# A change to a kernel

A Trainium2 kernel in raw Bass. Each change is traced through the code before it is run; then its result is given, and at the end why.

## The inputs

From the reference program:

~~~python
D_MODEL = 1024
BATCH = 1
SEQ = 1024
DEPTH = 2
GRID_W = 64
CTX_LEN = 256
MLA_HEADS = 8
MLA_NOPE = 64
MLA_ROPE = 32
MLA_V = 64
MLA_QK = MLA_NOPE + MLA_ROPE
MLA_WIDTH = MLA_HEADS * MLA_V
Q_RANK = 256
KV_RANK = 128
SC_WIDTH = 256
SC_K = 3
CF_WIDTH = 256
CF_K = 31
D_MIX = MLA_WIDTH + SC_WIDTH + CF_WIDTH
IN_SPLITS = (Q_RANK, KV_RANK, MLA_ROPE, MLA_WIDTH, SC_WIDTH, SC_WIDTH, SC_WIDTH, SC_WIDTH, 2 * CF_WIDTH, CF_WIDTH)
D_IN = Q_RANK + KV_RANK + MLA_ROPE + MLA_WIDTH + 4 * SC_WIDTH + 3 * CF_WIDTH
ROPE_THETA = 10000.0
Q_BLOCK = 128
EPS = 1e-6
LN_EPS = 1e-5
DEPTH_2 = 1
N_MOD = 6
ADA_SCALE = 0.5
DN_ALPHA = (2 * DEPTH_2) ** 0.25
DN_BETA = (8 * DEPTH_2) ** -0.25
SSD_HEADS = 8
SSD_HEAD_DIM = 64
SSD_INNER = SSD_HEADS * SSD_HEAD_DIM
SSD_GROUPS = 2
SSD_STATE = 128
SSD_CONV = 3
SSD_CHUNK = 128
SSD_XBC = SSD_INNER + 2 * SSD_GROUPS * SSD_STATE
RWKV_HEADS = 4
RWKV_HEAD_DIM = 64
RWKV_WIDTH = RWKV_HEADS * RWKV_HEAD_DIM
RWKV_DECAY_LORA = 64
GLA_HEADS = 4
def setup_inputs(seed=0):
    out = dict(first_inputs(seed))
    for name, value in second_inputs(seed + 1).items():
        if name != "x":
            out[name + "_2"] = value
    return out
def setup_inputs(seed=0):
    import zlib
    import numpy as np
    out = dict(_drawn_inputs(seed))
    spreads = {}
    factors = {'ctx': 3.96,
     'q_norm_w': 8.0,
     'kv_norm_w': 6.849,
     'q_head_norm_w': 8.0,
     'k_head_norm_w': 8.0,
     'cf_conv_b': 5.34,
     'cf_ln_w': 6.617,
     'cf_ln_b': 7.927,
     'cf_pw_b': 4.92,
     'ctx_2': 5.488,
     'c_ctx_2': 6.443,
     'ssd_conv_b_2': 23.3,
     'ssd_dt_bias_2': 81.76,
     'ssd_a_log_2': 2.678,
     'ssd_d_2': 38.528,
     'ssd_norm_w_2': 13.641,
     'rwkv_w2_2': 8.0,
     'rwkv_a0_2': 8.0,
     'rwkv_a2_2': 4.832,
     'rwkv_kk_2': 25.874,
     'rwkv_ka_2': 4.675,
     'rwkv_rk_2': 4.234,
     'rwkv_lnx_w_2': 36.89,
     'rwkv_lnx_b_2': 200.0,
     'gla_gu_2': 5.805,
     'gla_gb_2': 4.408,
     'gla_norm_w_2': 29.616,
     'ln2_b_2': 2.804}
    for name, (base, spread) in spreads.items():
        noise = np.random.default_rng([zlib.crc32(name.encode()), seed]).standard_normal(out[name].shape)
        drawn = base * np.exp(spread * noise) if base else spread * noise
        out[name] = jnp.asarray(drawn.astype(out[name].dtype))
    for name, factor in factors.items():
        out[name] = (out[name] * factor).astype(out[name].dtype)
    return out
~~~

## The kernel

This version passes the check below. Parts that the changes do not touch are left out, as marked.

~~~python
from contextlib import ExitStack, nullcontext
import numpy as np
import concourse.bass as bass
from concourse import mybir
F32 = mybir.dt.float32
U32 = mybir.dt.uint32
I32 = mybir.dt.int32
ALU = mybir.AluOpType
ACT = mybir.ActivationFunctionType
AX = mybir.AxisListType
P = 128
NCTX = 256
NX = 1024
# ... lines 14 to 16 left out
KT = D // P
# ... lines 18 to 22 left out
CO = 16
XO = 288
# ... lines 25 to 28 left out
XR, HR, ST, WB, WORK, VEC = 0, 10240, 20480, 24576, 24576, 49200
# ... lines 30 to 34 left out
def host_constants():
    parts, at, n = [], {}, 0
    def put(name, a):
        nonlocal n
        a = np.asarray(a, np.float32)
        full = np.zeros((P, a.shape[1]), np.float32)
        full[:a.shape[0]] = a
        parts.append(full)
        at[name] = (n, a.shape[1])
        n += a.shape[1]
# ... lines 45 to 52 left out
    half = lambda m: np.concatenate([m[:64, :64], m[:64, :64]], 0)
    put("id64", half(r == c))
    levels = {}
    for s in (1, 2, 4, 8, 16, 32):
# ... lines 57 to 59 left out
        if s > 1:
            put(f"lvu{s}", levels["lvu", s])
            put(f"lvl{s}", levels["lvl", s])
    put("lv1", np.concatenate([levels["lvu", 1], levels["lvl", 1], levels["lvu", 1]], 1))
    put("rm", np.concatenate([half(r < c), half(r > c), half(r < c)], 1))
    put("rpf", np.concatenate([half(r < c), half(r <= c), half(r <= c)], 1))
    put("rpb", np.concatenate([half(r > c), half(r >= c), half(r >= c)], 1))
    for name, C, scale in (("r", RCH, -np.exp(-0.5)), ("g", GCH, 1.0)):
        b = (r // C) == (c // C)
        if name == "g":
            put(name + "le", b & (r <= c))
            put(name + "ge", b & (r >= c))
        lo, hi = r % C < C // 2, r % C >= C // 2
        put(name + "cf", scale * ((b & (r <= c)) * 1.0 - (b & lo)))
        put(name + "cb", scale * ((b & (r >= c)) * 1.0 - (b & hi)))
# ... lines 75 to 82 stand in the diff
    put("turn", np.stack([TURN, np.cumsum(room) - room, room], 1))
    put("ip", r)
    put("four", r % 32 == c[:, :32])
    tpos = np.arange(NX)
    inv = 10000.0 ** (-np.arange(8, dtype=np.float32) / 8)
    ang = np.concatenate([(tpos // GRIDW)[:, None] * inv, (tpos % GRIDW)[:, None] * inv], 1).astype(np.float32)
    put("cos", np.cos(ang).reshape(8, P, 16).transpose(1, 0, 2).reshape(P, 128))
    put("sin", np.sin(ang).reshape(8, P, 16).transpose(1, 0, 2).reshape(P, 128))
    return np.concatenate(parts, 1), at
# ... lines 92 to 99 left out
    at, n = {}, 0
    for name, a, l in COLUMNS:
        at[name] = n
# ... lines 103 to 115 left out
    def of(self, *scope):
        return Points(self, scope)
class Points:
    def __init__(self, count, scope):
        self.count, self.scope, self.mine = count, scope, 0
    def hit(self, *name):
        c = self.count
        c.n += 1
        self.mine = c.n
        if name:
            c.known[self.scope + name] = c.n
        return c.sem
    def note(self, *name):
        self.count.known[self.scope + name] = self.mine
    def has(self, *name):
        return self.scope + name in self.count.known
    def at(self, *name):
        c = self.count
        return c.sem, (1 if c.dry else c.known[self.scope + name])
    def own(self):
        return self.count.sem, self.mine or max(self.count.n, 1)
# ... lines 137 to 143 left out
    def hit(self, *name):
        i, r = self.n % len(self.sems), self.n // len(self.sems)
        self.n += 1
        self.known[name] = (i, 16 * (r + 1))
        return self.sems[i]
    def at(self, *name):
        i, v = (0, 16) if self.dry else self.known[name]
        return self.sems[i], v
# ... lines 152 to 168 left out
def weave(*lanes):
    lanes = list(lanes)
# ... lines 171 to 174 left out
def staged(*lanes):
    lanes, t = sorted(lanes, key=lambda x: x[0]), 0
# ... lines 177 to 194 left out
        ps = ctx.enter_context(nc.psum_tensor("banks", [P, 8 * 512], F32))
# ... lines 196 to 209 left out
def program(nc, A, B, out, ar, ps, sems, known, pe, dve, act, pool, sp):
# ... lines 211 to 230 left out
    def bank(b, n=512, p=P):
# ... lines 232 to 235 left out
    def cm(name, rows=P):
        o, n = cat[name]
        return ar[0:rows, CONST + o:CONST + o + n]
# ... lines 239 to 247 left out
    X = reg(XR, 10240).rearrange("p (k t) -> p k t", k=KT)
    H = reg(HR, 10240).rearrange("p (k t) -> p k t", k=KT)
# ... lines 250 to 336 left out
    class tokens:
        def __init__(self, S, src, blocks):
            self.S, self.src, self.blocks = S, src, blocks
        def load(self, e):
            for t0, n in self.blocks:
                ld.turn(e)
                e.dma_start(X[:, :, t0:t0 + n], self.src[:, :, t0:t0 + n]).then_inc(ld.hit(self.S, t0), 16)
# ... lines 344 to 346 left out
        def __init__(self, sq, rs, mean, banks, opened=None, per_lane=0):
# ... lines 348 to 360 left out
    class normed:
        def __init__(self, S, src, dst, centre, eps, acol, scol, block, room, there, columns=lambda e: None, quick=False):
# ... lines 363 to 375 left out
        def bank_free(self, e):
            if self.q >= 2:
                e.wait_ge(*VC.of(*self.room.lanes[self.q - 2].name()).at("var"))
# ... lines 379 to 408 left out
        def vector(self, e):
# ... lines 410 to 425 left out
            if self.before:
                e.wait_ge(*VC.of(*self.before.name()).at("scaled", KT - 1))
# ... lines 428 to 433 left out
            for k in range(KT):
                e.tensor_tensor(self.part(self.dst, k), self.part(self.base, k), rs, ALU.mult).then_inc(Vn.hit("scaled", k), 1)
            yield
        def square(self, e, Vn, Sn, k):
# ... lines 438 to 441 left out
            last = self.room.before(self, k)
            if last:
                e.wait_ge(*TC.of(*last[0].name()).at("sq", last[1]))
            e.activation(self.sq[k][:, 0:self.n], self.part(self.base, k), ACT.Square).then_inc(Sn.hit("sq", k), 1)
        def scalar(self, e):
# ... lines 447 to 465 left out
            for k in range(KT):
                e.wait_ge(*Vn.at("scaled", k))
# ... lines 468 to 498 left out
    class project:
        def __init__(self, S, plan, src, norms, after, fine=None):
# ... lines 501 to 512 left out
        def step(self, n):
# ... lines 514 to 630 left out
    class preparation:
# ... lines 632 to 665 left out
        def setup_sync(self, e):
            S, l = self.S, self.l
            Tn, Vn, Sn, Gn = points(S)
            e.wait_ge(*VC.of(*self.final.name()).at("scaled", KT - 1))
# ... lines 670 to 683 left out
            for q in self.stored("kv") + self.stored("q"):
                e.wait_ge(*st.at(self.into.S, "st", q))
            load(self.sqa[:, 0:2, self.c0:T], u1[0:256, self.c0:T].rearrange("(k p) t -> p k t", p=P), "cq")
            load(self.sqa[:, 2, :], u1[256:384, :], "ckv")
            for q in self.stored("krt"):
                e.wait_ge(*st.at(self.into.S, "st", q))
# ... lines 690 to 725 left out
        def gpsimd(self, e):
            if self.last:
                for t0, n in TB3[1:]:
                    self.kept_after((t0, n))(e, KT - 1)
                    st.turn(e)
                    e.dma_start(B["x_d"][:, t0:t0 + n].rearrange("(k p) t -> p k t", p=P), X[:, :, t0:t0 + n]).then_inc(st.hit(self.S, "x", t0), 16)
# ... lines 732 to 875 left out
            e.tensor_tensor(qt_, qt_, hs.unsqueeze(2).broadcast_to([P, HN, QK]), ALU.mult).then_inc(Vn.hit("scaled", n), 1)
# ... lines 877 to 898 left out
    class first_into:
# ... lines 900 to 917 left out
        def jobs(self):
            l, last = self.l, self.last
# ... lines 920 to 936 left out
            strips("sc", None), strips("si", None), strips("sb", None)
# ... lines 938 to 945 left out
        def convolutions(self, e):
            l, last, cbuf = self.l, self.last, self.cbuf
            Vn = VC.of(self.S)
            ready = lambda name: SC.of(self.S).at("out", self.plan.ends[name])
            lo, hi = (XO, XO + NX) if last else (CO, XO + NX)
# ... lines 951 to 1052 left out
    class conv_end:
# ... lines 1054 to 1065 left out
        def vector(self, e):
            Tn, Vn, Sn, Gn = points(self.S)
            made = lambda *name: SC.of(self.IN).at("out", self.plan.ends[name])
            lo, hi, z, gc, cbuf = self.lo, self.hi, self.z, self.c_gate, self.cbuf
# ... lines 1070 to 1090 left out
                    e.tensor_tensor(z[ft][:, t0:t0 + n], z[ft][:, t0:t0 + n], rs, ALU.mult).then_inc(Vn.hit("scaled", si, ft), 1)
# ... lines 1092 to 1096 left out
        def gates(self, e):
            Tn, Vn, Sn, Gn = points(self.S)
            made = lambda *name: SC.of(self.IN).at("out", self.plan.ends[name])
            lo, hi, z, gc = self.lo, self.hi, self.z, self.c_gate
# ... lines 1101 to 1167 left out
    def attention(l, last):
        S = f"att{l}"
        Tn, Vn, Sn, Gn = points(S)
        KTt = reg(WORK, 10240, 96).rearrange("p (h t) -> p h t", h=HN)
        V = reg(WORK + 10240, 5120).rearrange("p (j n) -> p j n", j=NT)
# ... lines 1173 to 1193 left out
        def before(n, q, step=1):
# ... lines 1195 to 1318 left out
        def core_scalar(e):
# ... lines 1320 to 1324 left out
            for n in range(N):
                c = mx[n % 8]
                e.wait_ge(*Vn.at("max", n))
                for q, j0, jn in parts(n):
                    if before(n, q, 2) is not None:
                        e.wait_ge(*Tn.at("turn", before(n, q, 2), q))
                    e.activation(pr[n % 2][:, P * j0:P * (j0 + jn)], bank(q)[:, 0:P * jn], ACT.Exp, bias=c[:, 3:4], scale=-1.0, accum_out=c[:, 4 + q:5 + q]).then_inc(Sn.hit("exp", n, q), 1)
# ... lines 1332 to 1356 left out
    h4 = lambda a: a.rearrange("p (h n) -> p h n", h=4)
# ... lines 1358 to 1373 left out
        def of(self, *use):
            return self.banks[self.uses.index(use) % len(self.banks)]
# ... lines 1376 to 1383 left out
    def mixers():
        ssd, gla = "ssd", "gla"
        al = Bump(0)
        xs = al(5120).rearrange("p (j n) -> p j n", j=NT)
        bt = al(2560).rearrange("p (j n) -> p j n", j=NT)
        Y = al(4096).rearrange("p (j n) -> p j n", j=8)
# ... lines 1390 to 1394 left out
        before = al.o
# ... lines 1396 to 1402 left out
        al = Bump(before)
        gd, gu, gb_, gtmp = al(1280), al(128), [al(128), al(128)], al(2560)
        al = Bump(CB)
        sets = [dict(acs=al(128), q=al(128), k=al(128), kT=al(128), qx=al(512), kx=al(512), sc=al(512), st=al(256), ds=al(256)) for _ in range(2)]
        assert al.o <= CB + 4 * PW
        al = Bump(CB)
        gend = [dict(a=al(256), b=al(256), t=al(256), s=al(4)) for _ in range(2)]
        al = Bump(CB + 8 * PW)
# ... lines 1411 to 1423 left out
        def hb(a, d, ti, full=True):
# ... lines 1425 to 1482 left out
        def prepare_vector(e):
# ... lines 1484 to 1526 left out
            e.memset(Y, 0.0).then_inc(Vn.hit(), 1)
# ... lines 1528 to 1539 left out
        def prepare_scalar(e):
# ... lines 1541 to 1545 left out
            e.activation(gtmp, gtmp, ACT.Exp).then_inc(Sn.hit("gsoft"), 1)
            e.wait_ge(*Vn.at("soft"))
            e.activation(la, la, ACT.Exp).then_inc(Sn.hit("soft"), 1)
            e.wait_ge(*ld.at(ssd, "alg"))
            e.activation(alg, alg, ACT.Exp).then_inc(Sn.hit("alg"), 1)
# ... lines 1551 to 1558 left out
            e.activation(ea, ps[:, 0:320], ACT.Exp).then_inc(Sn.hit(), 1)
            e.activation(ed, ps[:, 512:832], ACT.Exp).then_inc(Sn.hit(), 1)
            e.activation(et_, ps[:, 1024:1184], ACT.Exp).then_inc(Sn.hit("decays"), 1)
            e.wait_ge(*Tn.at("sums"))
            e.activation(GS, bank(7)[:, 0:160], ACT.Exp).then_inc(Sn.hit("sums"), 1)
# ... lines 1564 to 1568 left out
        class states:
            def vector(self, e):
                Tn, Vn, Sn, Gn = points(ssd)
                prep = VC.of("prep")
                def entering(n):
                    step, d = items[n]
                    if n >= 2:
                        e.wait_ge(*Tn.at("in", n - 2))
                    e.tensor_tensor(h8(xer[n % 2]), h8(xs[:, order[d][step], :]), hb(dte, d, order[d][step]), ALU.mult).then_inc(Vn.hit("x", n), 1)
                entering(0)
                for n, (step, d) in enumerate(items):
# ... lines 1580 to 1591 left out
                    if n in offs:
# ... lines 1593 to 1595 left out
                        e.tensor_tensor(Y[:, ti - 2, :], Y[:, ti - 2, :], yo, ALU.add).then_inc(Vn.hit("Y", ti, d), 1)
# ... lines 1597 to 1617 left out
        class chunks32:
# ... lines 1619 to 1627 left out
            def tensor(self, e):
# ... lines 1629 to 1633 left out
                op.then_inc(Tn.hit("cum"), 1)
# ... lines 1635 to 1642 left out
                if self.want:
# ... lines 1644 to 1647 left out
                    op.then_inc(Tn.hit("sc"), 1)
# ... lines 1649 to 1666 left out
            def vector(self, e):
                n, d, ti, b = self.n, self.d, self.ti, self.b
                Tn, Vn, Sn, Gn = points("scan", n)
                e.wait_ge(*Tn.at("cum"))
# ... lines 1671 to 1685 left out
                if self.want:
                    e.tensor_tensor(b["sc"].rearrange("p (h n) -> p h n", h=4), self.B.rearrange("p (h n) -> p h n", h=4), cm("gle" if d == 0 else "gge").unsqueeze(1).broadcast_to([P, 4, P]), ALU.mult).then_inc(Vn.hit("sct"), 1)
# ... lines 1688 to 1704 left out
            def scalar(self, e):
# ... lines 1706 to 1713 left out
                e.activation(b["q"], b["acs"], ACT.Exp).then_inc(Sn.hit("eq"), 1)
                e.activation(b["k"], b["acs"], ACT.Exp, scale=-1.0).then_inc(Sn.hit("ek"), 1)
# ... lines 1716 to 1731 left out
        class inside:
# ... lines 1733 to 1735 left out
            def last(self, c, name):
                return c.of("inside", self.r - 1).at(*name)
            def tensor(self, e):
                r, ti = self.r, self.ti
                Tn, Vn, Sn, Gn = points("inside", r)
                def products(g):
                    e.wait_ge(*Vn.at("m", 2 * g + 1))
                    if r and not g:
                        e.wait_ge(*self.last(VC, ("sum",)))
# ... lines 1745 to 1749 left out
                if r:
                    e.wait_ge(*self.last(SC, ("exp", 3)))
# ... lines 1752 to 1770 left out
            def vector(self, e):
# ... lines 1772 to 1774 left out
                if r:
                    e.wait_ge(*self.last(VC, ("m", 3)))
# ... lines 1777 to 1781 left out
                if r:
                    e.wait_ge(*self.last(TC, ("yh", 1)))
                for d in range(2):
                    e.tensor_tensor(h8(xde[d]), h8(xs[:, ti, :]), hb(dtt, d, ti, False), ALU.mult).then_inc(Vn.hit(), 1)
                for u in range(4):
                    e.wait_ge(*Sn.at("exp", u))
                    e.tensor_tensor(h4(md[u]), h4(md[u]), gm[u].unsqueeze(1).broadcast_to([P, 4, P]), ALU.mult).then_inc(Vn.hit("m", u), 1)
# ... lines 1789 to 1792 left out
                e.tensor_tensor(Y[:, ti - 2, :], Y[:, ti - 2, :], self.y, ALU.add).then_inc(Vn.hit("sum"), 1)
                yield
            def scalar(self, e):
                r, ti = self.r, self.ti
                Tn, Vn, Sn, Gn = points("inside", r)
                def wide(u):
# ... lines 1799 to 1801 left out
                    elif r:
                        e.wait_ge(*self.last(TC, ("seg", u + 2)))
                    for h in range(4):
                        lac = 16 * ti + 8 * d + 4 * g + h
                        e.activation(lh[u % 2][:, P * h:P * h + P], masks[d][1], ACT.Copy, scale=la[:, lac:lac + 1]).then_inc(Sn.hit("lh", u), 1)
                wide(0)
                yield
                for u in range(4):
# ... lines 1810 to 1812 left out
                    if r:
                        e.wait_ge(*self.last(TC, ("yh", u // 2)))
                    e.activation(md[u], self.seg, ACT.Exp).then_inc(Sn.hit("exp", u), 1)
                    yield
        class ssd_end:
            def __init__(self, r):
                self.r, self.ti, self.b = r, inner[r], end_of[r % 2]
            def vector(self, e):
# ... lines 1821 to 1825 left out
                for d in range(2):
                    if VC.of(ssd).has("Y", ti, d):
                        e.wait_ge(*VC.of(ssd).at("Y", ti, d))
                e.wait_ge(*VC.of("inside", r).at("sum"))
                e.wait_ge(*Vn.own())
                e.tensor_tensor(b["y"], b["y"], Y[:, ti - 2, :], ALU.add).then_inc(Vn.hit(), 1)
# ... lines 1832 to 1841 left out
            def scalar(self, e):
# ... lines 1843 to 1845 left out
                for g in range(2):
                    e.activation(Y[:, ti - 2, 256 * g:256 * g + 256], b["y"][:, 256 * g:256 * g + 256], ACT.Square, accum_out=b["s"][:, g:g + 1]).then_inc(Sn.hit("square", r), 1)
# ... lines 1848 to 1852 left out
                for g in range(2):
                    e.activation(b["y"][:, 256 * g:256 * g + 256], b["y"][:, 256 * g:256 * g + 256], ACT.Copy, scale=b["s"][:, g:g + 1]).then_inc(Sn.hit("y", r), 1)
# ... lines 1855 to 1858 left out
                for k in range(4):
                    e.activation(b["t"][:, P * k:P * k + P], bank(r % 2)[:, P * k:P * k + P], ACT.Copy, scale=col("ssd_norm_w", k)).then_inc(Sn.hit("out", r), 1)
# ... lines 1861 to 1873 left out
        class gla_end:
            def __init__(self, r):
                self.r, self.ti, self.b = r, inner[r], gend[r % 2]
            def vector(self, e):
# ... lines 1878 to 1886 left out
                e.tensor_reduce(b["s"], h4(b["b"]), AX.X, ALU.add).then_inc(Vn.hit(), 1)
# ... lines 1888 to 1896 left out
                e.tensor_tensor(h4(b["a"]), h4(b["a"]), b["s"].unsqueeze(2).broadcast_to([P, 4, 64]), ALU.mult).then_inc(Vn.hit("y", r), 1)
                yield
            def scalar(self, e):
# ... lines 1900 to 1908 left out
                for k in range(2):
                    e.activation(b["t"][:, P * k:P * k + P], bank(4 + r % 2)[:, P * k:P * k + P], ACT.Copy, scale=col("gla_norm_w", k)).then_inc(Sn.hit("out", r), 1)
# ... lines 1911 to 1943 left out
    def rwkv():
        al = Bump(0)
        RK = al(10240).rearrange("p (j n) -> p j n", j=NT)
# ... lines 1947 to 1953 stand in the diff
        mark = al.o
        mix = "rwkv"
        heads = lambda a: a.rearrange("p (g n) -> p g n", n=64)
        met = []
        for ti in (ti for step in zip(*order) for ti in step):
            if ti not in met:
                met.append(ti)
        def scan_sync(e):
# ... lines 1962 to 1968 left out
            for i, (nm, dst) in enumerate((("w2", w2), ("a2", a2))):
                load(lo_[i], B["lo_d"][P * i:P * i + P, :], "lo", i)
# ... lines 1971 to 1978 left out
        def there(e, n, *parameters):
            for i in parameters if n < 2 else ():
                e.wait_ge(*ld.at(mix, "row", i))
            step, d = items[n]
            if next(i for i, (s_, f) in enumerate(items) if order[f][s_] == order[d][step]) == n:
                e.wait_ge(*ld.at(mix, "tile", order[d][step]))
        al.o = mark
        z3 = lambda a: a.rearrange("p (g v) -> p g v", g=2)
        h64 = lambda a: a.rearrange("p (h n) -> p h n", n=64)
        both4 = lambda nm: cm(nm).unsqueeze(1).broadcast_to([P, 4, 64])
        LEVELS = (2, 4, 8, 16, 32)
        PERIOD, LONG = 7, 18
        half = [slice(0, 64), slice(64, 128)]
        items = [(step, d) for step in range(NT) for d in range(2)]
        wanted = lambda step, d: order[d][step] >= 2
        class lane:
            def __init__(self, i):
                self.la2, self.kd, self.bb, self.acs, self.ep, self.em, self.ex = (al(n) for n in (512, 256, 256, 256, 256, 256, 256))
                self.sg, self.aa = self.la2[:, 0:256], self.la2[:, 256:512]
                self.al_, self.be, self.ka, self.rh = (al(256) for _ in range(4))
                self.tr = al(1024)
                self.aT, self.bT, self.kT, self.rT = (self.tr[:, 256 * j:256 * j + 256].rearrange("p (g t) -> p g t", g=2) for j in range(4))
                self.AB, self.BQ = al(512), al(768)
                self.AN = self.AB[:, 256:512]
                self.BT, self.QK_, self.QB = (self.BQ[:, 256 * j:256 * j + 256] for j in range(3))
                self.TTN, self.XX = al(512), al(256)
                self.TT_, self.TN = self.TTN[:, 0:256], self.TTN[:, 256:512]
# ... lines 2006 to 2012 stand in the diff
                    give = self.sl.give
                    give("lo", n), give("cum", n), give("tr", n, 0), give("tr", n, 1)
                    for q in range(2):
# ... lines 2016 to 2021 left out
        lanes = [lane(i) for i in range(3)]
        def grams(b, want):
            return [((b.bT, b.aT), (b.aT, b.bT)), ((b.kT, b.aT), (b.kT, b.rT), (b.bT, b.rT)) if want else ((b.kT, b.aT),)]
        def pre_tensor(e, n):
            Tn, Vn, Sn, Gn = points("rwkv_scan")
            step, d = items[n]
            b, f, hp, ti, want = lanes[n % 3], d == 0, half[d], order[d][step], wanted(step, d)
            sl, tok, v = b.sl, slice(P * ti, P * ti + P), V[:, ti, :]
            o = sl.of("lo", n)
            sl.free(e, Vn, Sn, "lo", n)
            if n == 0:
                for name in (("lo", 0), ("lo", 1), ("w2",), ("a2",)):
# ... lines 2034 to 2036 left out
            op.then_inc(Tn.hit("lo", n), 1)
            yield
            yield
            o = sl.of("cum", n)
            sl.free(e, Vn, Sn, "cum", n)
# ... lines 2042 to 2048 stand in the diff
            for q, pair in enumerate(((b.al_, b.be), (b.ka, b.rh) if want else (b.ka,))):
                o = sl.of("tr", n, q)
                sl.free(e, Vn, Sn, "tr", n, q)
# ... lines 2052 to 2057 left out
            for gi, grp in enumerate(grams(b, want)):
                e.wait_ge(*Sn.at("free", "tr", n, gi))
                for pa in range(2):
                    sl.free(e, Vn, Sn, "gram", n, gi, pa)
                for q, (lhs, rhs) in enumerate(grp):
                    for g in range(2):
                        for c in range(2):
                            for pa in range(2):
                                o = P * q + 64 * g
                                op = e.matmul(sl.of("gram", n, gi, pa)[half[c], o:o + 64], lhs[half[pa], g, half[c]], rhs[half[pa], g, half[c]], start=True, stop=True)
# ... lines 2068 to 2110 left out
            for h in range(4):
                hs_ = slice(64 * h, 64 * h + 64)
                for c, tp in enumerate(half):
                    op = e.matmul(sl.of("wt", n, c)[tp, 256 + 64 * h:320 + 64 * h], b.TT_[tp, hs_], b.X1[tp, hs_], start=True, stop=True)
            op.then_inc(Tn.hit("ub", n), 1)
            yield
        def pre_vector(e, n):
            Tn, Vn, Sn, Gn = points("rwkv_scan")
            step, d = items[n]
            b, f, ti, want = lanes[n % 3], d == 0, order[d][step], wanted(step, d)
            sl, r, k, kk = b.sl, R[:, ti, :], K[:, ti, :], KK[:, ti, :]
            there(e, n, *((0, 1, 5) if f else (2, 3)))
            e.wait_ge(*Tn.at("lo", n))
            if n >= 3 and wanted(*items[n - 3]):
                e.wait_ge(*Gn.at("q1", n - 3))
            e.tensor_tensor(b.la2, sl.of("lo", n), rows[:, 512 * d:512 * d + 512], ALU.add).then_inc(Vn.hit("free", "lo", n), 1)
# ... lines 2127 to 2129 left out
            e.scalar_tensor_tensor(b.kd, b.aa, 1.0, rb[5], ALU.subtract, ALU.mult).then_inc(Vn.hit(), 1)
            e.tensor_tensor(b.bb, kk, b.aa, ALU.mult).then_inc(Vn.hit(), 1)
            e.wait_ge(*Vn.own())
# ... lines 2133 to 2138 stand in the diff
            e.wait_ge(*Sn.at("ex", n))
            e.tensor_tensor(b.al_, kk, b.ex, ALU.mult).then_inc(Vn.hit(), 1)
            e.tensor_tensor(b.be, b.bb, b.em, ALU.mult).then_inc(Vn.hit("tr", n, 0), 1)
            e.tensor_tensor(b.ka, b.kd, b.em, ALU.mult).then_inc(Vn.hit("tr", n, 1), 1)
            if want:
                e.tensor_tensor(b.rh, r, b.ep, ALU.mult).then_inc(Vn.hit("tr", n, 1), 1)
# ... lines 2145 to 2153 stand in the diff
                dst = (b.AB, b.BQ)[gi][:, 0:256 * w_].rearrange("p (q g two n) -> p two q g n", q=w_, g=2, two=2)
                o_, nc_ = cat[("rm", "rpf" if f else "rpb")[gi]]
                o_ = CONST + o_ + (64 if gi == 0 and not f else 0)
                msk = ar[:, o_:o_ + 64 * w_].rearrange("p (q n) -> p q n", q=w_).unsqueeze(2).broadcast_to([P, w_, 2, 64])
                e.wait_ge(*Tn.at("gram", n, gi))
                for pa in range(2):
                    e.tensor_tensor(dst[:, pa], sl.of("gram", n, gi, pa)[:, 0:P * w_].rearrange("p (q g n) -> p q g n", q=w_, g=2), msk, ALU.mult).then_inc(Vn.hit("free", "gram", n, gi, pa), 1)
                if gi == 0:
# ... lines 2162 to 2166 left out
                    e.tensor_tensor(h64(b.TTN), cm("id64").unsqueeze(1).broadcast_to([P, 8, 64]), h64(b.TTN), ALU.subtract).then_inc(Vn.hit("tt", n, 0), 1)
                yield
            for li, s_ in enumerate(LEVELS):
# ... lines 2170 to 2172 left out
                e.tensor_tensor(b.TTN[:, 0:w_], b.TTN[:, 0:w_], sl.of("tt", n, s_)[:, 0:w_], ALU.subtract).then_inc(Vn.hit("free", "tt", n, s_), 1)
                Vn.note("tt", n, li + 1)
                yield
            yield
        def pre_scalar(e, n):
            Tn, Vn, Sn, Gn = points("rwkv_scan")
            step, d = items[n]
            b, ti, want = lanes[n % 3], order[d][step], wanted(step, d)
            sl = b.sl
            e.wait_ge(*Vn.at("free", "lo", n))
            e.activation(b.la2, b.la2, ACT.Sigmoid).then_inc(Sn.hit("sig", n), 1)
            yield
            yield
# ... lines 2186 to 2194 stand in the diff
            yield
            if n >= 3:
                e.wait_ge(*Tn.at("end", n - 3))
            for q in range(2):
                w_ = 512 if want or q == 0 else 256
                e.wait_ge(*Tn.at("tr", n, q))
                e.activation(b.tr[:, 512 * q:512 * q + w_], sl.of("tr", n, q)[:, 0:w_], ACT.Copy).then_inc(Sn.hit("free", "tr", n, q), 1)
# ... lines 2202 to 2204 left out
            for li, s_ in enumerate(LEVELS):
                e.wait_ge(*Tn.at("x", n, li))
                e.activation(b.XX, sl.of("x", n, s_)[:, 0:256], ACT.Copy).then_inc(Sn.hit("free", "x", n, s_), 1)
                yield
                if s_ == 2:
                    e.wait_ge(*Tn.at("x1", n))
                    e.activation(b.X1, sl.of("x1", n)[:, 0:256], ACT.Copy).then_inc(Sn.hit("free", "x1", n), 1)
                yield
            e.wait_ge(*Tn.at("ub", n))
            for c, tp in enumerate(half):
                e.activation(b.WTv[:, :, tp], sl.of("wt", n, c)[:, 0:P].rearrange("p (g t) -> p g t", g=2), ACT.Copy, scale=-1.0).then_inc(Sn.hit("turned", n, c), 1)
            for c, tp in enumerate(half):
                e.activation(b.UB[tp, :], sl.of("wt", n, c)[tp, 256:512], ACT.Copy, scale=-1.0).then_inc(Sn.hit("free", "wt", n, c), 1)
            yield
        def pre_gpsimd(e, n):
            Tn, Vn, Sn, Gn = points("rwkv_scan")
            step, d = items[n]
# ... lines 2222 to 2230 left out
            if want:
                if n >= 3 and wanted(*items[n - 3]):
                    e.wait_ge(*Vn.at("bonus", n - 3))
                e.tensor_tensor(b.q1, R[:, ti, :], b.kd, ALU.mult).then_inc(Gn.hit(), 1)
                e.wait_ge(*Gn.own())
                e.tensor_tensor(b.q1, b.q1, rb[6], ALU.mult).then_inc(Gn.hit("q1", n), 1)
# ... lines 2237 to 2246 left out
                if li < 3:
                    masked(li + 2)
                yield
# ... lines 2250 to 2257 stand in the diff
        chains = [chain(0), chain(1)]
        last_chunk = lambda step, ci: step == NT - 1 and ci == 1
        def chain_tensor(e, n):
            Tn, Vn, Sn, Gn = points("rwkv_scan")
            step, d = items[n]
            b, s, ti, want = lanes[n % 3], chains[d], order[d][step], wanted(step, d)
            v, o = V[:, ti, :], s.bank
            yield
# ... lines 2266 to 2276 stand in the diff
                if not last_chunk(step, ci):
                    for g in range(2):
                        for first, (lhs, rhs) in enumerate(((b.ka, v), (b.be, s.U))):
                            for pa in range(2):
                                h = 2 * g + pa
                                hs_ = slice(64 * h, 64 * h + 64)
                                op = e.matmul(o[half[pa], 256 + 64 * g:320 + 64 * g], lhs[tp, hs_], rhs[tp, hs_], start=not first, stop=bool(first))
                    op.then_inc(Tn.hit("dz", n, ci), 1)
# ... lines 2285 to 2293 stand in the diff
                            for tp in half:
                                op = e.matmul(o[tp, hs_], lhs[tp, hs_], rhs[tp, hs_], start=False, stop=lhs is b.QB and h % 2 == 1)
                op.then_inc(Tn.hit("end", n), 1)
            else:
                Tn.note("end", n)
            yield
        def chain_vector(e, n):
            Tn, Vn, Sn, Gn = points("rwkv_scan")
# ... lines 2302 to 2315 stand in the diff
                e.wait_ge(*Tn.at("u", n, ci))
                e.wait_ge(*Sn.at("free", "wt", n, 1))
                e.tensor_tensor(s.U[tp, :], s.bank[tp, 0:256], b.UB[tp, :], ALU.add).then_inc(Vn.hit("u", n, ci), 1)
                yield
                if not last_chunk(step, ci):
# ... lines 2321 to 2332 stand in the diff
                if there < n:
                    e.wait_ge(*Vn.at("chain_end", there))
                e.tensor_tensor(Y[:, ti - 2, :], Y[:, ti - 2, :], s.bank[:, 0:256], ALU.add).then_inc(Vn.hit("chain_end", n), 1)
# ... lines 2336 to 2338 left out
            return lanes_ + [(PERIOD * n + LONG, then(n)) for n in range(len(items))] if then else lanes_
        def clear(e):
            Tn, Vn, Sn, Gn = points("rwkv_scan")
# ... lines 2342 to 2348 stand in the diff
        staged(*stages(lambda n: pre_tensor(pe, n), lambda n: chain_tensor(pe, n)))
        staged(*stages(lambda n: pre_vector(dve, n), lambda n: chain_vector(dve, n)))
        staged(*stages(lambda n: pre_scalar(act, n)))
        staged(*stages(lambda n: pre_gpsimd(pool, n)))
        gate()
        al.o = mark
# ... lines 2355 to 2360 left out
        each = lambda a: a.unsqueeze(2).broadcast_to([P, 16, 64])
        row4 = lambda a: a.unsqueeze(1).broadcast_to([P, 4, 256])
        by4 = lambda a: a.rearrange("p (j n) -> p j n", j=4)
# ... lines 2364 to 2369 stand in the diff
                e.wait_ge(*Vn.own())
                e.tensor_scalar(mean[i], mean[i], 1.0 / 64, None, ALU.mult).then_inc(Vn.hit(), 1)
                e.wait_ge(*Vn.own())
                e.tensor_tensor(heads(t1[i]), y, each(mean[i]), ALU.subtract).then_inc(Vn.hit("sub", i), 1)
            for i in range(2):
                v, bonus = V[:, 4 * i + 2:4 * i + 6, :].rearrange("p j (h n) -> p j h n", n=64), BS[:, 16 * i + 8:16 * i + 24].rearrange("p (j h) -> p j h", j=4)
                e.wait_ge(*Sn.at("sq", i))
                e.tensor_reduce(root[i], heads(sq[i]), AX.X, ALU.add).then_inc(Vn.hit(), 1)
                e.wait_ge(*Vn.own())
                e.tensor_scalar(root[i], root[i], 1.0 / 64, 64e-5, ALU.mult, ALU.add).then_inc(Vn.hit("var", i), 1)
                e.tensor_tensor(t2[i].rearrange("p (j h n) -> p j h n", j=4, n=64), v, bonus.unsqueeze(3).broadcast_to([P, 4, 4, 64]), ALU.mult).then_inc(Vn.hit(), 1)
# ... lines 2381 to 2429 left out
    def moe_sparse(m2):
# ... lines 2431 to 2436 left out
        al = Bump(6144 * SLOTS)
# ... lines 2438 to 2442 left out
        al = Bump(20480)
# ... lines 2444 to 2451 left out
        zt = al(1024)
        cnt, nbk, inc, start = al(64), al(64), al(64), al(64)
        big, over = al(512), al(512)
        here, room, key, above, placed, who = al(64), al(64), al(64), al(64), al(P), al(64)
# ... lines 2456 to 2464 left out
        both = ps[:, 512:1536]
# ... lines 2466 to 2478 left out
        def route_sync(e):
# ... lines 2480 to 2489 left out
            e.dma_start(r_d[1].rearrange("(a p) n -> p a n", p=P), zt.unsqueeze(1).broadcast_to([P, NR // P, D])).then_inc(ld.hit("route", "zr1"), 16)
# ... lines 2491 to 2546 left out
        def route_vector(e):
# ... lines 2548 to 2551 left out
            e.memset(zt, 0.0).then_inc(Vn.hit("zero"), 1)
            e.memset(ini, 0.0).then_inc(Vn.hit(), 1)
            for i in range(4):
                e.wait_ge(*Vn.own())
                e.tensor_scalar(s1[:, 2:3], cm("ip"), float(NX + P * i), None, ALU.add).then_inc(Vn.hit(), 1)
# ... lines 2557 to 2564 left out
            for ti in range(8):
                e.wait_ge(*Vn.own())
                e.tensor_scalar(s1[:, 0:1], cm("ip"), 128.0 * ti, None, ALU.add).then_inc(Vn.hit(), 1)
# ... lines 2568 to 2618 left out
            e.scalar_tensor_tensor(key[0:64, :], cnt[0:64, :], 64.0, cm("iota", 64), ALU.mult, ALU.subtract).then_inc(Vn.hit(), 1)
            e.scalar_tensor_tensor(kc[0:64, 1:2], kc[0:64, 0:1], 64.0, cm("ip", 64), ALU.mult, ALU.subtract).then_inc(Vn.hit(), 1)
            e.wait_ge(*Vn.own())
            e.tensor_scalar(above[0:64, :], key[0:64, :], kc[0:64, 1:2], None, ALU.is_lt).then_inc(Vn.hit("above"), 1)
# ... lines 2623 to 2625 left out
            e.tensor_reduce(share, t8(CW), AX.X, ALU.add).then_inc(Vn.hit(), 1)
            e.wait_ge(*Tn.at("order"))
            e.scalar_tensor_tensor(who[0:64, :], rank, turn[:, 0:1], cm("iota", 64), ALU.is_equal, ALU.mult).then_inc(Vn.hit(), 1)
# ... lines 2629 to 2631 left out
            e.tensor_reduce(word[0:64, 0:1], who[0:64, :], AX.X, ALU.add).then_inc(Vn.hit(), 1)
# ... lines 2633 to 2641 left out
            e.tensor_tensor(big.rearrange("p (e j) -> p e j", j=8), cnt.unsqueeze(2).broadcast_to([P, 64, 8]), cm("thr").unsqueeze(1).broadcast_to([P, 64, 8]), ALU.is_gt).then_inc(Vn.hit(), 1)
            e.wait_ge(*Vn.own())
            e.tensor_reduce(nbk, big.rearrange("p (e j) -> p e j", j=8), AX.X, ALU.add).then_inc(Vn.hit(), 1)
# ... lines 2645 to 2649 left out
            e.tensor_scalar(here, inc, cm("ip"), None, ALU.is_le).then_inc(Vn.hit(), 1)
# ... lines 2651 to 2664 left out
            def slots_of(ti):
                cs, ks = slice(64 * ti, 64 * ti + 64), slice(8 * ti, 8 * ti + 8)
                e.wait_ge(*Vn.own())
                e.tensor_tensor(eq, cm("iota").unsqueeze(1).broadcast_to([P, 8, 64]), IDX[:, ks].unsqueeze(2).broadcast_to([P, 8, 64]), ALU.is_equal).then_inc(Vn.hit(), 1)
# ... lines 2669 to 2671 left out
                e.tensor_reduce(DK[:, ks], bg, AX.X, ALU.add).then_inc(Vn.hit(), 1)
# ... lines 2673 to 2677 left out
                e.tensor_reduce(PR[:, ks, 1], bg, AX.X, ALU.add).then_inc(Vn.hit(), 1)
# ... lines 2679 to 2686 left out
            e.tensor_reduce(word[:, 1:2], here, AX.X, ALU.add).then_inc(Vn.hit(), 1)
# ... lines 2688 to 2695 left out
        def route_gpsimd(e):
# ... lines 2697 to 2702 left out
            e.dma_start(h_d[NX:NR, :].rearrange("(a p) n -> p a n", p=P), zt.unsqueeze(1).broadcast_to([P, 4, D])).then_inc(st.hit("route", "zh"), 16)
            st.turn(e)
            e.dma_start(r_d[0][NX:NR, :].rearrange("(a p) n -> p a n", p=P), zt.unsqueeze(1).broadcast_to([P, 4, D])).then_inc(st.hit("route", "zr"), 16)
# ... lines 2706 to 2756 left out
        def shared_scalar(e):
            Tn, Vn, Sn, Gn = points("shared")
            def rows_out(kind, ti):
# ... lines 2760 to 2765 left out
                e.activation((stg if kind == "H" else xst)[ti % 2], both, ACT.Copy, scale=1.0 if kind == "H" else ALPHA).then_inc(Sn.hit("turned", n), 1)
# ... lines 2767 to 2781 left out
        def shared_vector(e):
            Tn, Vn, Sn, Gn = points("shared")
            for q in range(9):
# ... lines 2785 to 2789 left out
                if q:
# ... lines 2791 to 2796 left out
                    e.wait_ge(*Sn.at("turned", turn_at["X", p]))
# ... lines 2798 to 2802 left out
        al = Bump(mark)
# ... lines 2804 to 2811 left out
        class blocks:
# ... lines 2813 to 2828 left out
            def sync(self, e):
                S, ld = self.S, self.ld
                Tn, Vn, Sn, Gn = self.points()
                for i in range(self.n):
                    if i >= SLOTS:
                        e.wait_ge(*Tn.at("down", self.last[i - SLOTS]))
# ... lines 2835 to 2837 left out
            def gpsimd(self, e):
                S, q0, q1, st = self.S, self.q0, self.q1, self.st
# ... lines 2840 to 2861 left out
            def tensor(self, e):
                S, q0, q1, ld, st = self.S, self.q0, self.q1, self.ld, self.st
# ... lines 2864 to 2911 left out
            def vector(self, e):
                S, q0, q1, st = self.S, self.q0, self.q1, self.st
# ... lines 2914 to 2936 left out
            def scalar(self, e):
                S, q0, q1 = self.S, self.q0, self.q1
# ... lines 2939 to 3013 left out
        def end_vector(e):
# ... lines 3015 to 3027 left out
            def last(i):
# ... lines 3029 to 3048 left out
    def beginning():
        mod = modulation("layer0mod", A["w_mod"][0], "bmod0", "c", "cc", 3072, 32768, 3, mod_view(0, 24), first_columns(0))
        tok = tokens("tokens", A["tokens"], TB3)
        first = first_into(0, False, "layer0mod", tok.there, lambda e, i: None, room_wide())
# ... lines 3053 to 3063 left out
    def first_to_second(ended):
        mod = modulation("layer1mod", A["w_mod"][1], "bmod1", "c", "cc", 3072, 32768, 3, mod_view(1, 24), first_columns(1))
        outp = out_project("layer0out", A["w_out"][0], TB3, mod_view(0, 24), ended.columns)
        first = first_into(1, True, "layer1mod", outp.there, outp.done, room_plain())
        first.prep.kept_after = outp.there
# ... lines 3069 to 3083 left out
        for g, at, of in ((0, 0, 8), (2, 8, 32)):
# ... lines 3085 to 3087 left out
    class mixing:
# ... lines 3089 to 3114 left out
        def vector(self, e):
# ... lines 3116 to 3124 left out
            e.tensor_tensor(cc_[:, 9:18], cc_[:, 9:18], mu(3), ALU.subtract).then_inc(Vn.hit("own"), 1)
            def mix(n):
                i, a, o = self.ORDER[n], self.strips[n], self.outs[n % 3]
                mc = [reg(cols["mu"] + 9 * j + i, 1) for j in range(4)]
                first, grid = a[:, CO:CO + NCTX], a[:, XO:XO + NX]
# ... lines 3130 to 3248 left out
    def second_to_third(ended):
# ... lines 3250 to 3272 left out
        into = project("in2", plan, H, [n0, n1, n2], outp.done)
# ... lines 3274 to 3286 left out
        def convolve(e):
            Tn, Vn, Sn, Gn = points("in2")
            cw, lo, hi = cols["xcw"], CO, XO + NX
# ... lines 3290 to 3302 left out
        def activated(e):
            Tn, Vn, Sn, Gn = points("in2")
            lo, hi = CO, XO + NX
# ... lines 3306 to 3321 left out
    def third_out():
# ... lines 3323 to 3342 left out
        lanes = lambda f: [(1 + 8 * i, f(ln[i])) for i in range(4)] + [(14 + 8 * i, f(n3[i])) for i in range(4)]
# ... lines 3344 to 3389 left out
~~~

## The check

Each version is built for the chip and then run in the instruction-level simulator with its race detector on. The run must end, and the outputs must be finite and agree with the reference within bounds. A version can fail by a data race, a semaphore race, a deadlock, NaN or inf, wrong values, a read of memory that it has not written, or a refusal by the build. The simulator fills memory that was never written with NaN and refuses most reads of bytes that still belong to an earlier tile.

## Change 1, to the kernel above

~~~diff
--- before.py
+++ after.py
@@ -75,8 +75,13 @@
         nch = P // C
         cc = np.arange(nch)[None, :]
         inb = (r // C) == cc
-        put(name + "sf", scale * np.concatenate([(inb & hi) * 1.0, (inb & lo) * 1.0], 1))
-        put(name + "sb", scale * np.concatenate([(inb & lo) * 1.0, (inb & hi) * 1.0], 1))
+        for key, first, last in (("sf", lo, hi), ("sb", hi, lo)):
+            a, z = (inb & first) * 1.0, (inb & last) * 1.0
+            if name == "r":
+                u, w = (0, 1) if key == "sf" else (1, 0)
+                put("r" + key, scale * np.stack([z[:, w], a[:, u], z[:, u] + a[:, w]], 1))
+            else:
+                put("g" + key, scale * np.concatenate([z, a], 1))
     put("iota", np.broadcast_to(c[:, :64], (P, 64)))
     put("thr", np.broadcast_to(128.0 * c[:, :8], (P, 8)))
     room = np.array([CAPS[rank] for rank in TURN])
@@ -1947,7 +1952,7 @@
         R, K, V, KK = (RK[:, :, 256 * i:256 * i + 256] for i in range(4))
         Y = al(2048).rearrange("p (j n) -> p j n", j=8)
         lo_ = [al(1280) for _ in range(3)]
-        BS = al(40)
+        BS = al(80)
         rows = al(256 * 9)
         rb = [rows[:, 256 * i:256 * i + 256] for i in range(9)]
         w2, a2, g2 = al(256), al(256), al(256)
@@ -2006,7 +2011,7 @@
                 self.am = [al(256), al(256)]
                 self.WT, self.X1, self.UB, self.q1 = (al(256) for _ in range(4))
                 self.WTv = z3(self.WT)
-                self.gs, self.sc = al(8), al(4)
+                self.gs, self.step = al(6), al(2)
                 self.gsv = self.gs.rearrange("p (g c) -> p g c", g=2)
                 self.sl = Slots([bank(2 * i), bank(2 * i + 1)])
                 for n in range(i, len(items), 3):
@@ -2042,7 +2047,7 @@
             e.wait_ge(*Sn.at("sig", n))
             op = e.matmul(o[:, 0:256], cm("rcf" if f else "rcb"), b.sg, start=True, stop=True)
             for g in range(2):
-                op = e.matmul(o[:, 256 + 4 * g:260 + 4 * g], b.sg[:, P * g:P * g + P], cm("rsf" if f else "rsb"), start=True, stop=True)
+                op = e.matmul(o[:, 256 + 3 * g:259 + 3 * g], b.sg[:, P * g:P * g + P], cm("rsf" if f else "rsb"), start=True, stop=True)
             op.then_inc(Tn.hit("cum", n), 1)
             yield
             yield
@@ -2133,6 +2138,8 @@
             e.scalar_tensor_tensor(b.kd, b.kd, 1.0, k, ALU.add, ALU.mult).then_inc(Vn.hit("kd", n), 1)
             e.wait_ge(*Sn.at("gs", n))
             e.scalar_tensor_tensor(b.acs, b.sg, float(np.exp(-0.5)), sl.of("cum", n)[:, 0:256], ALU.mult, ALU.add).then_inc(Vn.hit("free", "cum", n), 1)
+            if n >= 2:
+                e.tensor_tensor(b.step.unsqueeze(2), lanes[(n - 2) % 3].gsv[:, :, 0:1], b.gsv[:, :, 1:2], ALU.mult).then_inc(Vn.hit("step", n), 1)
             yield
             if n >= 3:
                 e.wait_ge(*Vn.at("chain_end", n - 3))
@@ -2145,9 +2152,7 @@
             yield
             if want:
                 e.wait_ge(*Gn.at("q1", n))
-                e.tensor_reduce(b.sc, h4(b.q1), AX.X, ALU.add).then_inc(Vn.hit("bonus", n), 1)
-                e.wait_ge(*Vn.own())
-                e.tensor_tensor(BS[:, 4 * ti:4 * ti + 4], BS[:, 4 * ti:4 * ti + 4], b.sc, ALU.add).then_inc(Vn.hit(), 1)
+                e.tensor_reduce(BS[:, 40 * d + 4 * ti:40 * d + 4 * ti + 4], h4(b.q1), AX.X, ALU.add).then_inc(Vn.hit("bonus", n), 1)
             yield
             for gi, grp in enumerate(grams(b, want)):
                 w_ = len(grp)
@@ -2186,9 +2191,10 @@
             e.wait_ge(*Tn.at("cum", n))
             if n >= 3:
                 e.wait_ge(*Vn.at("scaled", n - 3))
+                e.wait_ge(*Vn.at("step", n - 1))
             e.activation(b.ep, sl.of("cum", n)[:, 0:256], ACT.Exp).then_inc(Sn.hit(), 1)
             e.activation(b.em, sl.of("cum", n)[:, 0:256], ACT.Exp, scale=-1.0).then_inc(Sn.hit(), 1)
-            e.activation(b.gs, sl.of("cum", n)[:, 256:264], ACT.Exp).then_inc(Sn.hit("gs", n), 1)
+            e.activation(b.gs, sl.of("cum", n)[:, 256:262], ACT.Exp).then_inc(Sn.hit("gs", n), 1)
             e.wait_ge(*Vn.at("free", "cum", n))
             e.activation(b.ex, b.acs, ACT.Exp).then_inc(Sn.hit("ex", n), 1)
             yield
@@ -2250,8 +2256,9 @@
             yield
         class chain:
             def __init__(self, d):
-                self.zeros = al(768)
-                self.Z, self.zt = self.zeros[:, 0:256], [self.zeros[:, 256:512], self.zeros[:, 512:768]]
+                self.zeros = al(1280)
+                self.Z = self.zeros[:, 0:256]
+                self.zt = [[self.zeros[:, 256 + 512 * i + 256 * ci:512 + 512 * i + 256 * ci] for ci in range(2)] for i in range(2)]
                 self.U = al(256)
                 self.bank = bank(6 + d)
                 self.chunks = (0, 1) if d == 0 else (1, 0)
@@ -2266,11 +2273,11 @@
             for ci, c in enumerate(s.chunks):
                 tp = half[c]
                 e.wait_ge(*Sn.at("turned", n, 1))
-                e.wait_ge(*Vn.at("zt", n, ci))
                 if n >= 2:
                     e.wait_ge(*Vn.at("chain_end", n - 2))
+                e.wait_ge(*(Vn.at("zt", n, ci) if n >= 2 or ci else Vn.at("cleared")))
                 for g in range(2):
-                    op = e.matmul(o[tp, P * g:P * g + P], b.WTv[:, g, tp], z3(s.zt[ci])[:, g, :], start=True, stop=True)
+                    op = e.matmul(o[tp, P * g:P * g + P], b.WTv[:, g, tp], z3(s.zt[step % 2][ci])[:, g, :], start=True, stop=True)
                 op.then_inc(Tn.hit("u", n, ci), 1)
                 yield
                 e.wait_ge(*Vn.at("u", n, ci))
@@ -2285,9 +2292,10 @@
                 yield
             if want:
                 e.wait_ge(*Vn.at("scaled", n))
+                e.wait_ge(*Vn.at("read", n))
                 for g in range(2):
                     for cj, c in enumerate(s.chunks):
-                        op = e.matmul(o[half[c], P * g:P * g + P], b.rT[:, g, half[c]], z3(s.zt[cj])[:, g, :], start=True, stop=False)
+                        op = e.matmul(o[half[c], P * g:P * g + P], b.rT[:, g, half[c]], z3(s.zt[step % 2][cj])[:, g, :], start=True, stop=False)
                     for h in (2 * g, 2 * g + 1):
                         hs_ = slice(64 * h, 64 * h + 64)
                         for lhs, rhs in ((b.QK_, v), (b.QB, s.U)):
@@ -2302,14 +2310,7 @@
             step, d = items[n]
             b, s, ti, want = lanes[n % 3], chains[d], order[d][step], wanted(step, d)
             there = 2 * order[1 - d].index(ti) + 1 - d
-            def scaled(ci):
-                c = s.chunks[ci]
-                e.wait_ge(*Vn.own())
-                e.tensor_tensor(z3(s.zt[ci]), z3(s.Z), b.gsv[:, :, 2 + c:3 + c].broadcast_to([P, 2, P]), ALU.mult).then_inc(Vn.hit("zt", n, ci), 1)
-            e.wait_ge(*Sn.at("gs", n))
-            if n >= 2:
-                e.wait_ge(*Vn.at("chain_end", n - 2))
-            scaled(0)
+            zt = s.zt[step % 2]
             yield
             for ci, c in enumerate(s.chunks):
                 tp = half[c]
@@ -2321,12 +2322,18 @@
                     e.wait_ge(*Tn.at("dz", n, ci))
                     for pa in range(2):
                         pr_ = half[pa]
-                        e.tensor_tensor(z3(s.Z)[pr_, :, pr_], z3(s.zt[ci])[pr_, :, pr_], s.bank[pr_, 256:384].rearrange("p (g v) -> p g v", g=2), ALU.add).then_inc(Vn.hit(), 1)
+                        e.tensor_tensor(z3(s.Z)[pr_, :, pr_], z3(zt[ci])[pr_, :, pr_], s.bank[pr_, 256:384].rearrange("p (g v) -> p g v", g=2), ALU.add).then_inc(Vn.hit(), 1)
+                    Vn.note("read", n)
+                    into, by = (s.zt[1 - step % 2][0], lanes[(n + 2) % 3].step.unsqueeze(2)) if ci else (zt[1], b.gsv[:, :, 2:3])
                     e.wait_ge(*Vn.own())
-                    e.tensor_tensor(z3(s.Z), z3(s.Z), b.gsv[:, :, c:c + 1].broadcast_to([P, 2, P]), ALU.mult).then_inc(Vn.hit("chain_end", n), 1)
-                if ci == 0:
-                    scaled(1)
-                Vn.note("scaled", n)
+                    if ci:
+                        e.wait_ge(*Vn.at("step", n + 2))
+                        e.tensor_tensor(z3(into), z3(s.Z), by.broadcast_to([P, 2, P]), ALU.mult).then_inc(Vn.hit("zt", n + 2, 0), 1)
+                    else:
+                        e.wait_ge(*Sn.at("gs", n))
+                        e.tensor_tensor(z3(into), z3(s.Z), by.broadcast_to([P, 2, P]), ALU.mult).then_inc(Vn.hit("zt", n, 1), 1)
+                        Vn.note("scaled", n)
+                    Vn.note("chain_end", n)
                 yield
             if want:
                 e.wait_ge(*Tn.at("end", n))
@@ -2342,7 +2349,7 @@
             for s in chains:
                 e.memset(s.zeros, 0.0).then_inc(Vn.hit(), 1)
             e.memset(BS, 0.0).then_inc(Vn.hit(), 1)
-            e.memset(Y, 0.0).then_inc(Vn.hit(), 1)
+            e.memset(Y, 0.0).then_inc(Vn.hit("cleared"), 1)
             e.wait_ge(*Vn.own())
         scan_sync(sp)
         clear(dve)
@@ -2364,6 +2371,7 @@
         end = "rwkv_end"
         def end_vector(e):
             Tn, Vn, Sn, Gn = points(end)
+            e.tensor_tensor(BS[:, 0:40], BS[:, 0:40], BS[:, 40:80], ALU.add).then_inc(Vn.hit(), 1)
             for i in range(2):
                 y = heads(flat(Y[:, 4 * i:4 * i + 4, :]))
                 e.tensor_reduce(mean[i], y, AX.X, ALU.add).then_inc(Vn.hit(), 1)
~~~

### Trace

1. Hunks in order.
   - Host constants: `rsf`/`rsb` go from 4 to 3 columns; `gsf`/`gsb` are rebuilt.
   - `BS` 40 → 80 floats.
   - Lane: `gs` 8 → 6, `sc` (4) replaced by `step` (2); `gsv` becomes [P,2,3].
   - Cumulative matmul outputs move to columns 256:259 and 259:262.
   - `pre_vector`: new `step` product; the bonus reduce writes `BS` directly.
   - `pre_scalar`: new wait `Vn.at("step", n - 1)`; exp over 256:262.
   - Chain: `zeros` 768 → 1280, `zt` indexed [parity][ci].
   - `chain_tensor`: waits `zt`/`cleared`, a new wait `read`, parity index.
   - `chain_vector`: `scaled()` and its waits go; one multiply per chunk writes the next `zt`.
   - `clear` names its last hit; `end_vector` adds the halves of `BS`.

2. Constants. For `sf`, first=lo, last=hi, u=0, w=1, so the columns are exit of chunk 1, entry of chunk 0, and exit of 0 plus entry of 1. For `sb`, first=hi, last=lo, u=1, w=0, matching `self.chunks = (1, 0)`. The `r` of `put("ip", r)` serves as a [P,1] scalar, so `inb` is (P,2) and the stack of three (P,) vectors is (P,3). For `g`, `[z, a]` is [hi, lo] for sf and [lo, hi] for sb, the old order. Layout closed.

3. Shapes. `b.sg[:, P*g:P*g+P]` is 128x128 stationary and the moving operand is [128,3]; output 256 + 3g to 259 + 3g is three columns, and g=1 ends at 262. The exp reads 256:262 into 6 floats. Each address is 4-byte aligned, in one bank, and nothing accumulates across these matmuls. `step.unsqueeze(2)` and both `gsv` slices are [P,2,1]; all lie in SBUF, legal for VectorE.

4. Space. Base: 10240 + 2048 + 3840 + 80 + 2304 + 768 = 19280. A lane is 7680 + 8 = 7688, three make 23064. A chain is 1280 + 256, two make 3072. The end is 45416 floats, 3784 below `VEC` = 49200. The limit inside `Bump` is left out, but no printed region is crossed. The later buffers from `mark` shift by only 40 floats.

5. Arithmetic. Previously `zt = Z * entry`, `Z = (zt + dz) * exit`. Now after ci=0, `zt[1] = (zt[0] + dz) * gsv[2]`, where gsv[2] = exp(exit of the first + entry of the second). After ci=1 the next item's `zt[0] = (zt[1] + dz) * step`. `step` of n is `lanes[(n - 2) % 3].gsv[0] * b.gsv[1]`, and items alternate d, so n-2 is the same direction one step earlier. Equal. At n=0 and 1, `zt[0][0]` is zero, as zero times entry was.

6. Can `gs` be overwritten before `step` reads it? Item 2 reads lane 0, which holds item 0. Lane 0 is rewritten by item 3 on ScalarE after `Vn.at("step", 2)`. The other readers of item 0's `gs` are its own chain's ci=0 multiply, covered by "scaled" 0, and for items n≥2 their own `step`, earlier in the VectorE count. Middle trip n=10: rewrites lane 1 (item 7) after scaled 7 and step 9, and step 9 is the read of item 7's exit. Closed. RAW is `Sn.at("gs", n)`, which also covers gs n-2.

7. VectorE waits on its own counter for `step` n+2: is that issued earlier? `pre_vector` of n+2 starts at 7n+14. The lines 2127 to 2129 left out leave room for at most three yields, so step issues by 7n+17. The chain of n starts at 7n+18 and reaches ci=1's multiply at 7n+22. Earlier in the queue. ScalarE's gs n+2 in turn needs scaled n-1, issued at 7(n-1)+20 = 7n+13, and step n+1, near 7n+10. No cycle. At the last step `if not last_chunk(step, ci)` skips ci=1, so no n+2 outside the list is named.

8. `zt` hazards. Item n at parity s reads zt[s][0] and zt[s][1] in `u` and in the final output matmuls. During it, ci=1 writes zt[1-s][0], last read by item n-2, whose `Tn.at("end", n-2)` VectorE already met where wanted. Where n-2 is not wanted, the last readers are `u` and the Z add, both earlier. zt[s][1] was last used at n-4. Thus the output matmul of n sees intact entry states.

9. First reads: the slices end at 256 + 512 + 256 + 256 = 1280, all inside the memset. For n<2, ci=0 PE waits `Vn.at("cleared")`, hit after all memsets. For ci=1 it waits `zt n 1`; for n≥2 `zt n 0`, hit by item n-2.

10. Bank 6+d: does PE write while VectorE reads? `u` of ci=1 waits `zt n 1`, after the two dz reads of ci=0. The output matmuls wait "read" n, whose last note is ci=1's Z add. At the last step it is ci=0's, and there PE has waited `Vn.at("u", n, 1)`. The next item's `u` waits chain_end n-2, after the Y add. A collision question here closes.

11. "scaled" now falls at ci=0, earlier than before. Who leaned on the late point? ScalarE writes `b.UB` of item n, which VectorE read at ci=1 of n-3. ScalarE first waits `Tn.at("end", n - 3)`; PE reached that after `Vn.at("u", n-3, 1)`, directly or through dz, so the U add is complete. `ep` and `em` were read by `pre_vector` of n-3, before its chain. PE's output matmul needs zt[1], which "scaled" still covers. Any other use of "scaled" in omitted GpSimd lines cannot be judged.

12. Removed VectorE waits. Old `Sn.at("gs", n)` stands again before the ci=0 multiply. Old own-waits: Z add → own wait → multiply remains. The multiply reading Z, then the next Z write: between them PE waited `zt n 1` and produced dz, which VectorE waits on. `step` of item n+3 overwrites item n's value after `e.wait_ge(*Vn.own())` at a count far past item n-2's ci=1 read.

13. `BS`. Each (d, ti) writes its own four columns, 40d+4ti, at most 80, after the `clear` wait. Tiles 0 and 1 stay zero from the memset. Dropping the add needs no replacement wait, and "bonus" still marks the read of `q1`. In `end_vector` the halves are summed first; the following mean reduce is waited by `Vn.own()` on the same counter, so the sum has completed before `bonus = BS[:, 16i+8:16i+24]` is read. Range 8 to 40 is tiles 2 to 9.

14. Weighing. No fault is met. The riskiest new access is the read of another lane's `gsv` in the `step` product, closed by `e.wait_ge(*Vn.at("step", n - 1))` on ScalarE. The second is the overwrite of the next `zt`, closed by the parity index and the earlier `end` wait. What remains open is omitted uses of "scaled" and the `Bump` limit. The forecast is a pass.

Verdict before the run: it passes the check (chance of passing: 88 in 100).

### Result

The version passed the check. It also gave the right result on a Trainium2 chip.

## Why change 1 passed

A near version failed with a data race:

~~~text
PsumBankConflict: PSUM bank conflict (core 0): PE WRITE(banks) and the earlier DVE READ(banks) both use PSUM bank 6, partitions 0-31, and nothing orders them: the earlier instruction is DVE instruction #2669 and engine PE is only synchronized with DVE instructions through #2668.
Prior Instruction I-26801 : DVE TensorTensor wait:S[tensor_done]>=1731 out=[dt.float32@arena_set+42344:[[52900, 64], [128, 2], [1, 64]]] in=[dt.float32@arena_set+42856:[[52900, 64], [128, 2], [1, 64]], dt.float32@banks_set+3328:[[4096, 64], [1, 128]]] op=AluOpType.add  update:S[vector_done]++1
[cut]
~~~

From that version to this one:

~~~diff
--- before.py
+++ after.py
@@ -2293,4 +2293,5 @@
             if want:
                 e.wait_ge(*Vn.at("scaled", n))
+                e.wait_ge(*Vn.at("read", n))
                 for g in range(2):
                     for cj, c in enumerate(s.chunks):
@@ -2323,4 +2324,5 @@
                         pr_ = half[pa]
                         e.tensor_tensor(z3(s.Z)[pr_, :, pr_], z3(zt[ci])[pr_, :, pr_], s.bank[pr_, 256:384].rearrange("p (g v) -> p g v", g=2), ALU.add).then_inc(Vn.hit(), 1)
+                    Vn.note("read", n)
                     into, by = (s.zt[1 - step % 2][0], lanes[(n + 2) % 3].step.unsqueeze(2)) if ci else (zt[1], b.gsv[:, :, 2:3])
                     e.wait_ge(*Vn.own())
~~~

The tight spot is the handover of bank 6 + d to the output matmuls. Before the change, `Vn.note("scaled", n)` was last set after the second chunk's Z work, so `e.wait_ge(*Vn.at("scaled", n))` also covered that chunk's reads of `s.bank[pr_, 256:384]`. Now "scaled" is noted only under `ci == 0`. Without a further wait, the latest VectorE point that `chain_tensor` itself has waited for before the output is then `Vn.at("u", n, ci)` of the second chunk, ahead of that chunk's Z adds; the "scaled" wait that follows it names an earlier count. The added `e.wait_ge(*Vn.at("read", n))`, fed by `Vn.note("read", n)` after both Z adds, restores the order.

The near version lacks both lines. Its message names a DVE add reading `banks_set+3328` = 6·512 + 256, the dz columns of bank 6. It writes 42344, which is Z, from 42856 = Z + 512, which is `zt[0][1]`. That is the forward chain's `ci == 1` add on an even step, with `pa == 0`. PE was synchronized only through #2668, just before #2669. The PE write is likely the output matmul `o[half[c], P * g:P * g + P]`.

The columns differ, but the PSUM page's rule, which the message applies, is per bank × 32-partition quadrant: two engines there must be ordered. At the last step the second Z add is skipped and "read" keeps the first chunk's value.

The trace in hindsight. The forecast was right. Step 10 decided it: "The output matmuls wait "read" n, whose last note is ci=1's Z add" is the exact order whose absence gave the near version's conflict. The sums of step 4 recount, 19280 + 23064 = 42344, and the message prints that address for Z. Step 14 ranks the `gsv` read and the `zt` overwrite as riskiest and leaves the bank out of the ranking, though step 10 had closed it. Step 7 rests partly on left-out lines ("at most three yields"), and steps 4 and 11 leave the `Bump` limit and omitted uses of "scaled" open. The pass settles these for this build and for the simulator's race detector; the chip run adds a right result.

To carry over. When a semaphore note is moved to an earlier point, list every access that its waits covered, PSUM reads by another engine in other columns of the same bank included, and find a wait that still orders each one.
